# Moving the hidden-activation Strassen terms (slots 1, 2, 3, 5 of `hid`) from GpSimd to the Vector engine, across the up projection and the start of the down projection

A Trainium2 kernel in raw Bass, reviewed for correctness before it was run.

## The reference

~~~python
import math
import jax, jax.numpy as jnp
from jax import lax
import numpy as np
D_MODEL = 2048
BATCH = 1
SEQ = 512
DEPTH = 1
DEC_BATCH = 1
DEC_SEQ = 32
PAST_LEN = 1024
CHUNK = 64
Q_BLOCK = 128
D_MIX = D_MODEL
ATT_WIDTH = D_MIX // 2
ML_WIDTH = D_MIX - ATT_WIDTH
ATT_HEADS = 8
ATT_DV = ATT_WIDTH // ATT_HEADS
ATT_DQK = ATT_DV // 2
ML_HEADS = 8
ML_DK = ML_WIDTH // ML_HEADS
ML_DV = ML_WIDTH // ML_HEADS
CONV_W = 4
D_FF = 4 * D_MODEL
EPS = 1e-6
N_IN = 3 * ATT_WIDTH + 4 * ML_WIDTH + 2 * ML_HEADS
kernel_name = 'hymba_diffattn_mlstm_stream_step'
def rms_norm(x, w):
    xf = x.astype(jnp.float32)
    y = xf * lax.rsqrt(jnp.mean(xf * xf, axis=-1, keepdims=True) + EPS)
    return (y * w.astype(jnp.float32)).astype(x.dtype)
def split_in(h):
    sizes = (ATT_WIDTH,) * 3 + (ML_WIDTH,) * 4 + (ML_HEADS,) * 2
    cuts = [int(c) for c in np.cumsum(sizes)[:-1]]
    return jnp.split(h, cuts, axis=-1)
def causal_conv(u, buf, w, b):
    L = u.shape[1]
    full = jnp.concatenate([buf.astype(u.dtype), u], axis=1)
    acc = b
    for j in range(CONV_W):
        acc = acc + full[:, j:j + L] * w[j]
    return jax.nn.silu(acc), full[:, L:]
def diff_attn_block(q, k, v, lam, mask):
    s = jnp.einsum('bqhcd,bkhcd->bhcqk', q.astype(jnp.float32), k.astype(jnp.float32)) * (ATT_DQK ** -0.5)
    if mask is not None:
        s = jnp.where(mask, s, -jnp.inf)
    p = jax.nn.softmax(s, axis=-1)
    a = p[:, :, 0] - lam * p[:, :, 1]
    return jnp.einsum('bhqk,bkhd->bqhd', a, v.astype(jnp.float32)).astype(v.dtype)
def diff_attn_prompt(q, k, v, lam):
    B, L = q.shape[0], q.shape[1]
    nb = L // Q_BLOCK
    qb = jnp.moveaxis(q.reshape(B, nb, Q_BLOCK, ATT_HEADS, 2, ATT_DQK), 1, 0)
    key_chunk = jnp.arange(L) // CHUNK
    def body(args):
        i, qi = args
        q_chunk = (i * Q_BLOCK + jnp.arange(Q_BLOCK)) // CHUNK
        mask = key_chunk[None, :] <= q_chunk[:, None]
        return diff_attn_block(qi, k, v, lam, mask)
    out = lax.map(body, (jnp.arange(nb), qb))
    return jnp.moveaxis(out, 0, 1).reshape(B, L, ATT_HEADS, ATT_DV)
def mlstm_chunk(carry, inp):
    C, n, m = carry
    q, k, v, ig, lf = inp
    L = q.shape[2]
    b = jnp.cumsum(lf, axis=-1)
    causal = jnp.tril(jnp.ones((L, L), dtype=bool))
    log_d = jnp.where(causal, b[..., :, None] - b[..., None, :] + ig[..., None, :], -jnp.inf)
    log_inter = b + m[..., None]
    m_t = jnp.maximum(log_inter, jnp.max(log_d, axis=-1))
    d = jnp.exp(log_d - m_t[..., None])
    w_inter = jnp.exp(log_inter - m_t)
    qk = jnp.einsum('bhtd,bhsd->bhts', q, k) * d
    num = w_inter[..., None] * jnp.einsum('bhtd,bhde->bhte', q, C) + jnp.einsum('bhts,bhse->bhte', qk, v)
    den = w_inter * jnp.einsum('bhtd,bhd->bht', q, n) + jnp.sum(qk, axis=-1)
    h = num / jnp.maximum(jnp.abs(den), jnp.exp(-m_t))[..., None]
    m_new = m_t[..., -1]
    w_c = jnp.exp(b[..., -1] + m - m_new)
    w_s = jnp.exp(b[..., -1:] - b + ig - m_new[..., None])
    C_new = w_c[..., None, None] * C + jnp.einsum('bhs,bhsd,bhse->bhde', w_s, k, v)
    n_new = w_c[..., None] * n + jnp.einsum('bhs,bhsd->bhd', w_s, k)
    return (C_new, n_new, m_new), h
def mlstm_prompt(carry, q, k, v, ig, lf):
    B, H, L, _ = q.shape
    nc = L // CHUNK
    blk = lambda t: jnp.moveaxis(t.reshape(B, H, nc, CHUNK, *t.shape[3:]), 2, 0)
    carry, h = lax.scan(mlstm_chunk, carry, (blk(q), blk(k), blk(v), blk(ig), blk(lf)))
    return carry, jnp.moveaxis(h, 0, 2).reshape(B, H, L, ML_DV)
def heads(u):
    B, L, _ = u.shape
    return u.reshape(B, L, ML_HEADS, -1).transpose(0, 2, 1, 3).astype(jnp.float32)
def layer(x, l, p, past):
    B, L, _ = x.shape
    xn = rms_norm(x, p['norm1_w'])
    aq, ak, av, mq, mk, mv, mo, mi, mf = split_in(xn @ p['w_in'])
    q = rms_norm(aq.reshape(B, L, ATT_HEADS, 2, ATT_DQK), p['q_norm_w'])
    k = rms_norm(ak.reshape(B, L, ATT_HEADS, 2, ATT_DQK), p['k_norm_w'])
    v = av.reshape(B, L, ATT_HEADS, ATT_DV)
    lam_init = 0.8 - 0.6 * math.exp(-0.3 * l)
    lqk = p['lambda_qk'].astype(jnp.float32)
    lam = jnp.exp(jnp.sum(lqk[0] * lqk[1])) - jnp.exp(jnp.sum(lqk[2] * lqk[3])) + lam_init
    if past is None:
        att = diff_attn_prompt(q, k, v, lam)
        conv_buf = jnp.zeros((B, CONV_W - 1, 2 * ML_WIDTH), x.dtype)
        C0 = jnp.zeros((B, ML_HEADS, ML_DK, ML_DV), jnp.float32)
        n0 = jnp.zeros((B, ML_HEADS, ML_DK), jnp.float32)
        m0 = jnp.zeros((B, ML_HEADS), jnp.float32)
    else:
        k_cache, v_cache, C0, n0, m0, conv_buf = past
        k_all = jnp.concatenate([k_cache.reshape(B, -1, ATT_HEADS, 2, ATT_DQK).astype(k.dtype), k], axis=1)
        v_all = jnp.concatenate([v_cache.astype(v.dtype), v], axis=1)
        att = diff_attn_block(q, k_all, v_all, lam, None)
        C0 = C0.astype(jnp.float32)
        n0 = n0.astype(jnp.float32)
        m0 = m0.astype(jnp.float32)
    att = (rms_norm(att, p['att_norm_w']) * (1.0 - lam_init)).reshape(B, L, ATT_WIDTH).astype(x.dtype)
    qk_c, conv_new = causal_conv(jnp.concatenate([mq, mk], axis=-1), conv_buf, p['conv_w'], p['conv_b'])
    qh = heads(qk_c[..., :ML_WIDTH])
    kh = heads(qk_c[..., ML_WIDTH:]) * (ML_DK ** -0.5)
    vh = heads(mv)
    gates = (jnp.concatenate([mi, mf], axis=-1) + p['b_gates']).astype(jnp.float32)
    ig = gates[..., :ML_HEADS].transpose(0, 2, 1)
    lf = jax.nn.log_sigmoid(gates[..., ML_HEADS:]).transpose(0, 2, 1)
    if past is None:
        (C1, n1, m1), h = mlstm_prompt((C0, n0, m0), qh, kh, vh, ig, lf)
    else:
        (C1, n1, m1), h = mlstm_chunk((C0, n0, m0), (qh, kh, vh, ig, lf))
    h = h.transpose(0, 2, 1, 3)
    o = jax.nn.sigmoid(mo.astype(jnp.float32)).reshape(B, L, ML_HEADS, ML_DV)
    ml = (rms_norm(h, p['ml_norm_w']) * o).reshape(B, L, ML_WIDTH).astype(x.dtype)
    x = x + jnp.concatenate([att, ml], axis=-1) @ p['w_out']
    hn = rms_norm(x, p['norm2_w'])
    x = x + jnp.square(jax.nn.relu(hn @ p['w_up'])) @ p['w_down']
    return x, (k.reshape(B, L, ATT_HEADS, 2 * ATT_DQK), v, C1, n1, m1, conv_new)
def setup_inputs(seed: int = 0) -> dict:
    key = jax.random.key(seed)
    ks = jax.random.split(key, 24)
    nrm = lambda kk, shape, s: s * jax.random.normal(kk, shape, jnp.float32)
    b_gates = jnp.concatenate([nrm(ks[12], (DEPTH, ML_HEADS), 0.1),
                               3.0 + nrm(ks[13], (DEPTH, ML_HEADS), 0.1)], axis=-1)
    return {
        'x_prompt': nrm(ks[0], (BATCH, SEQ, D_MODEL), 1.0),
        'x_sample': nrm(ks[1], (DEC_BATCH, DEC_SEQ, D_MODEL), 1.0),
        'cache_k': nrm(ks[2], (DEPTH, DEC_BATCH, PAST_LEN, ATT_HEADS, 2 * ATT_DQK), 1.0),
        'cache_v': nrm(ks[3], (DEPTH, DEC_BATCH, PAST_LEN, ATT_HEADS, ATT_DV), 1.0),
        'state_C': nrm(ks[4], (DEPTH, DEC_BATCH, ML_HEADS, ML_DK, ML_DV), 0.1),
        'state_n': nrm(ks[5], (DEPTH, DEC_BATCH, ML_HEADS, ML_DK), 0.1),
        'state_m': nrm(ks[6], (DEPTH, DEC_BATCH, ML_HEADS), 0.5),
        'state_conv': nrm(ks[7], (DEPTH, DEC_BATCH, CONV_W - 1, 2 * ML_WIDTH), 1.0),
        'norm1_w': 1.0 + nrm(ks[8], (DEPTH, D_MODEL), 0.02),
        'w_in': nrm(ks[9], (DEPTH, D_MODEL, N_IN), D_MODEL ** -0.5),
        'conv_w': nrm(ks[10], (DEPTH, CONV_W, 2 * ML_WIDTH), CONV_W ** -0.5),
        'conv_b': nrm(ks[11], (DEPTH, 2 * ML_WIDTH), 0.02),
        'b_gates': b_gates,
        'q_norm_w': 1.0 + nrm(ks[14], (DEPTH, ATT_DQK), 0.02),
        'k_norm_w': 1.0 + nrm(ks[15], (DEPTH, ATT_DQK), 0.02),
        'lambda_qk': nrm(ks[16], (DEPTH, 4, ATT_DQK), 0.1),
        'att_norm_w': 1.0 + nrm(ks[17], (DEPTH, ATT_DV), 0.02),
        'ml_norm_w': 1.0 + nrm(ks[18], (DEPTH, ML_DV), 0.02),
        'w_out': nrm(ks[19], (DEPTH, D_MIX, D_MODEL), D_MIX ** -0.5),
        'norm2_w': 1.0 + nrm(ks[20], (DEPTH, D_MODEL), 0.02),
        'w_up': nrm(ks[21], (DEPTH, D_MODEL, D_FF), D_MODEL ** -0.5),
        'w_down': nrm(ks[22], (DEPTH, D_FF, D_MODEL), D_FF ** -0.5),
    }
def reference(x_prompt, x_sample, cache_k, cache_v, state_C, state_n, state_m, state_conv,
              norm1_w, w_in, conv_w, conv_b, b_gates, q_norm_w, k_norm_w, lambda_qk,
              att_norm_w, ml_norm_w, w_out, norm2_w, w_up, w_down):
    yp, ys = x_prompt, x_sample
    sp, ss = [], []
    for l in range(DEPTH):
        p = {'norm1_w': norm1_w[l], 'w_in': w_in[l], 'conv_w': conv_w[l], 'conv_b': conv_b[l],
             'b_gates': b_gates[l], 'q_norm_w': q_norm_w[l], 'k_norm_w': k_norm_w[l],
             'lambda_qk': lambda_qk[l], 'att_norm_w': att_norm_w[l], 'ml_norm_w': ml_norm_w[l],
             'w_out': w_out[l], 'norm2_w': norm2_w[l], 'w_up': w_up[l], 'w_down': w_down[l]}
        yp, st_p = layer(yp, l, p, None)
        ys, st_s = layer(ys, l, p, (cache_k[l], cache_v[l], state_C[l], state_n[l],
                                    state_m[l], state_conv[l]))
        sp.append(st_p)
        ss.append(st_s)
    k_prompt, v_prompt, C_prompt, n_prompt, m_prompt, conv_prompt = [jnp.stack([s[i] for s in sp]) for i in range(6)]
    k_sample, v_sample, C_sample, n_sample, m_sample, conv_sample = [jnp.stack([s[i] for s in ss]) for i in range(6)]
    return (yp, ys, k_prompt, v_prompt, C_prompt, n_prompt, m_prompt, conv_prompt,
            k_sample, v_sample, C_sample, n_sample, m_sample, conv_sample)
_drawn_inputs = setup_inputs
def setup_inputs(seed=0):
    import zlib
    import numpy as np
    out = dict(_drawn_inputs(seed))
    spreads = {}
    factors = {'q_norm_w': 5.559,
     'k_norm_w': 3.015,
     'att_norm_w': 5.625,
     'ml_norm_w': 8.0,
     'norm2_w': 3.427}
    for name, (base, spread) in spreads.items():
        noise = np.random.default_rng([zlib.crc32(name.encode()), seed]).standard_normal(out[name].shape)
        drawn = base * np.exp(spread * noise) if base else spread * noise
        out[name] = __import__('jax').numpy.asarray(drawn.astype(out[name].dtype))
    for name, factor in factors.items():
        out[name] = (out[name] * factor).astype(out[name].dtype)
    return out
~~~

## The kernel before

This version passed the check below.

Parts that the change does not touch are left out, as marked.

~~~python
from contextlib import ExitStack
import concourse.bass as bass
from concourse import mybir
D_MODEL, SEQ, DEC, PAST = 2048, 512, 32, 1024
HEADS, DK, DQK = 8, 128, 64
D_FF = 4 * D_MODEL
CONV_W = 4
EPS = 1e-6
LAM_INIT = 0.2
P = 128
T = SEQ + DEC
HB = T // 2
KT = D_MODEL // P
NCH = SEQ // P
PER_HEAD = 7
MK, MQ, K_, Q_, V_, MV, MO = range(7)
ROUNDS = HEADS * PER_HEAD
HALF = KT // 2
PAIRS = D_FF // P // 2
OUT_PAIRS = KT // 2
STEPS = 2 * PAIRS
EARLY = KT - 2
TWICE = 10
OUT_ORDER = ([(g, kk, kk == 0, kk == EARLY - 1) for g in range(TWICE) for kk in range(EARLY)]
             + [(g, kk, kk == 0, kk == KT - 1) for g in range(TWICE, KT) for kk in range(KT)]
             + [(KT + g, kk, kk == EARLY, kk == KT - 1) for g in range(TWICE) for kk in range(EARLY, KT)])
OUT_MAIN = (len(OUT_ORDER) - TWICE * (KT - EARLY)) // 4
OUT_SHIFT = 4
MIX_FIRST = 3
OUT_ENDS = [[g for i, (g, _, _, end) in enumerate(OUT_ORDER) if end and i // 4 == r] for r in range(4 * KT)]
U_GATES = 0
U_HEAD = 1
U_OUT = U_HEAD + ROUNDS
U_END = U_OUT + KT
QW = 4 * P
QUARTERS = 4 * U_END
PAD = CONV_W - 1
UW = T + 2 * PAD
CW = UW - PAD
CS = SEQ + PAD
SPLIT = [t for h in range(HEADS) for t in (h, HEADS + h)]
OUT_TILE = [8, 9, 10, 0, 1, 2, 3, 4, 5, 6, 11, 12, 13, 14, 15, 7]
X2_ORDER = OUT_TILE[TWICE:] + OUT_TILE[:TWICE]
B1_TILES = max(X2_ORDER.index(t) for t in range(HALF, KT)) + 1
LAST_PLACES = (12, 13, 14, 15)
MIX_LAST = SPLIT[EARLY:]
OTHERS = [i for i in range(2 * KT) if i not in LAST_PLACES]
EARLY_TILES = [t for t in range(KT) if t not in MIX_LAST]
HI_PLACE = {t: i for t, i in zip(MIX_LAST + EARLY_TILES, LAST_PLACES[0:2] + tuple(OTHERS[:EARLY]))}
LO_PLACE = {t: i for t, i in zip(MIX_LAST + EARLY_TILES, LAST_PLACES[2:4] + tuple(OTHERS[EARLY:]))}
X2_FIRST = KT - TWICE
OFF = [0, 128, 384, 768]
AW = 1280
SAMPLE_KQ = 256 + P
ATO = {0: 0, 1: 512, 3: 896, 2: 1024}
SB = (PAST + DEC) // 3
BIG = 1e30
LN_MAX = 2.0 ** 63
GR = 40
S_N1 = 0
S_N2 = S_N1 + KT
S_CW = S_N2 + KT
S_CB = S_CW + 2 * HEADS * CONV_W
S_QN = S_CB + 2 * HEADS
S_KN = S_QN + 1
S_AN = S_KN + 1
S_MN = S_AN + 1
S_BG = S_MN + 1
S_M0 = S_BG + 1
S_SC = S_M0 + 1
S_LQ = S_SC + 2 * HEADS * PAD
S_ALL = S_LQ + 4 * DQK
ACT_LINKS = 6
N_CONSTS = 19
BETWEEN = (4, 9, 13)
GATE_LO = 64
GATE_SLOT = 3
DVE_LINKS = 23
A11, A12, A21, A22 = range(4)
S_1, S_2, S_3 = range(3)
SLOT = (0, 1, 2, 0, 1, 3, 2)
PLACE = (0, 1, 3, 4, 5, 2, 6)
STARTS = (True, True, True, True, False, True, False)
FREE_AFTER = (-3, -2, 0, 1, 2, -1, 3)
LO_AT = (2, 3, 4, 5, 6, 0, 1)
BW = HALF * P
FIRST_LOAD = 35
PLAIN = ((A11, 0, 0, 0), (A11, 0, 1, 2), (A21, 1, 0, 1), (A21, 1, 1, 3),
         (A12, 3, 4, 0), (A22, 2, 4, 1), (A12, 3, 6, 2), (A22, 2, 6, 3))
PLAIN_GROUPS = ((0,), (1,), (2, 3), (4, 5), (6,), (7,))
PLAIN_W = ((A11, 0), (A21, 1), (A12, 3), (A22, 2))
FIRST_HI = {39: 0, 41: 1, 42: 2, 43: 3}
FIRST_LO = {41: 0, 42: 1, 43: 2, 44: 3}
SECOND_LOAD = 45
SECOND_SUM = {48: 0, 50: 1, 52: 2}
FORM_AT = {0: 0, 1: 4, 2: 5, 3: 6, 4: 2, 5: 7, 6: 3}
FORMS_UP = 8
F_BYTES = 2 * 7 * HALF * HB * 4
class Step:
# ... lines 100 to 103 left out
    def __mul__(self, n):
        return Step(self.first * n, self.per * n, self.reg)
    def mod(self, n):
        assert self.per % n == 0
        return self.first % n
# ... lines 109 to 111 left out
def build(nc, xT, wstream, wpairs, smalls, kcT, vc, c0, yT, k_out, v_out, st_out, m_out, conv_out):
    f32, f32r = mybir.dt.float32, mybir.dt.float32r
    ALU, ACT, AX = mybir.AluOpType, mybir.ActivationFunctionType, mybir.AxisListType
    ctx = ExitStack()
    with ctx:
        def sb(name, shape, dt=f32):
            return ctx.enter_context(nc.sbuf_tensor(name, shape, dt))
        def sem(name):
            return ctx.enter_context(nc.semaphore(name))
# ... lines 121 to 126 left out
        with nc.sbuf_tensor("res", [P, KT, T], f32) as res:
            pass
        hid = sb("hid", [P, 2, 8, HB])
        with nc.sbuf_tensor("form_raw", [P, 7, HALF, HB], f32) as form_raw:
            pass
        with (nc.sbuf_tensor("forms_lo", [P, 7, HALF, HB], f32r) as forms_lo,
              nc.sbuf_tensor("forms_hi", [P, 7, HALF, HB], f32r) as forms_hi):
            pass
        with nc.sbuf_tensor("under_t2", [P, 12, HALF, HB], f32):
            with nc.sbuf_tensor("t2_raw", [P, HALF, HB], f32) as t2_raw:
                pass
        with nc.sbuf_tensor("under_forms", [P, F_BYTES // 4], f32):
            with (nc.sbuf_tensor("wa", [P, 4, BW], f32) as wa, nc.sbuf_tensor("ws", [P, 3, BW], f32) as ws,
                  nc.sbuf_tensor("wp_hi", [P, 4, BW], f32r) as wp_hi, nc.sbuf_tensor("wp_lo", [P, 4, BW], f32r) as wp_lo,
                  nc.sbuf_tensor("y_first", [P, HB], f32) as y_first, nc.sbuf_tensor("x_first", [P, HB], f32) as x_first,
                  nc.sbuf_tensor("cbuf", [P, 2, 2, HB], f32) as cbuf):
# ... lines 143 to 148 left out
        with nc.sbuf_tensor("sq_lo", [P, 2, T], f32r) as sq_lo:
# ... lines 150 to 152 left out
        psum = ctx.enter_context(nc.psum_tensor("psum", [P, 8, 512], f32))
# ... lines 154 to 161 left out
        pp = psum[:, 4:8, :]
        y_old = hid[:, 1, 0:4, :]
        bank_y, bank_x, bank_z, bank_4 = (psum[:, i, 0:HB] for i in range(4))
        BANKS = (bank_y, bank_x, bank_z, bank_4, bank_y, bank_x, bank_z)
# ... lines 166 to 173 left out
        hid_dram = nc.dram_tensor("hidden_forms", [PAIRS, P, 7, HB], f32, kind="Internal").ap()
        rows_dram = nc.dram_tensor("gate_rows", [3, HEADS, T], f32, kind="Internal").ap()
# ... lines 176 to 196 left out
        with phase_a:
            def sa(name, shape, dt=f32):
                return phase_a.enter_context(nc.sbuf_tensor(name, shape, dt))
# ... lines 200 to 208 left out
            with nc.sbuf_tensor("big_r", [P, 3, AW], f32r) as big_r:
# ... lines 210 to 274 left out
            c11_done, c12_done, c21_done, c22_done = sem("c11_done"), sem("c12_done"), sem("c21_done"), sem("c22_done")
            relu_ready, squared = sem("relu_ready"), sem("squared")
            term_ready = sem("term_ready")
            hid_stored = [sem(f"hid_stored{i}") for i in range(2)]
            hid_loaded = [sem(f"hid_loaded{i}") for i in range(2)]
# ... lines 280 to 303 left out
            def _(sp):
# ... lines 305 to 377 left out
                sp.wait_ge(yT_stored[1], 16 * (TWICE // 4 * 2 + 4))
            @block.gpsimd
            def _(pool):
                n = [0]
                def const(ins):
                    n[0] += 1
                    ins.then_inc(consts_ready, 1)
                    pool.wait_ge(consts_ready, n[0])
                const(nc.gpsimd.memset(ones, 1.0))
                const(nc.gpsimd.memset(ident[:], 0.0))
                const(nc.gpsimd.memset(blk_r[:].bitcast(f32), 1.0))
                const(nc.gpsimd.memset(v_tok[:, NCH, :], 0.0))
                const(nc.gpsimd.memset(kw_tok[:, NCH, :], 0.0))
                const(nc.gpsimd.memset(v_aug[:, NCH, 0:DK], 0.0))
                const(nc.gpsimd.memset(causal[:], 0.0))
                const(nc.gpsimd.memset(q_s[:], 0.0))
                const(nc.gpsimd.memset(mk_u[:, 0:PAD], 0.0))
                const(nc.gpsimd.memset(mq_u[:, 0:PAD], 0.0))
                const(nc.gpsimd.memset(v_aug[:, :, DK:DK + 1], 1.0))
                const(nc.gpsimd.memset(acc[:], 0.0))
                const(nc.gpsimd.memset(zero_row, 0.0))
                const(nc.gpsimd.memset(lam_sel[0:32, :], 1.0))
                const(nc.gpsimd.memset(eps_col[:], EPS))
                const(nc.gpsimd.affine_select(out=ident[:], in_=ident[:], compare_op=ALU.not_equal, fill=1.0,
                                              base=0, pattern=[[-1, P]], channel_multiplier=1))
                const(nc.gpsimd.memset(blk_r[0:64, 64:128].bitcast(f32), 0.0))
                const(nc.gpsimd.memset(blk_r[64:128, 0:64].bitcast(f32), 0.0))
                const(nc.gpsimd.affine_select(out=causal[:], in_=causal[:], compare_op=ALU.is_ge, fill=BIG,
                                              base=0, pattern=[[1, P]], channel_multiplier=-1))
                assert n[0] == N_CONSTS, n
# ... lines 408 to 423 left out
                def store_head(p):
                    pool.wait_ge(qk_ready, (p + 1).v)
                    dma_after_waits(k_out[bass.ds(p.v, 1)].rearrange("a p n -> p (a n)"), k_T[:], kv_stored)
                    nc.gpsimd.memset(q_lo[64:128, 0, :].bitcast(f32), 0.0)
                    nc.gpsimd.memset(q_lo[0:64, 1, :].bitcast(f32), 0.0).then_inc(q_lo_cleared, 1)
                    pool.dma_start(v_out[bass.ds(p.v, 1)].rearrange("a p n -> p (a n)"), v_T[:]).then_inc(kv_stored, 16)
                    pool.wait_ge(state_ready, (p + 1).v)
                    dma_after_waits(st_out[bass.ds(p.v, 1)].rearrange("a s p n -> p (a s) n"),
                                    state[:, NCH - 1:NCH + 1, :], st_stored)
                def prologue(h):
                    pool.wait_ge(gates_exp, 1)
                    pool.dma_start(rows_dram[0], gates[4][0:HEADS, :]).then_inc(rows_stored, 16)
                    pool.dma_start(rows_dram[1], gates[6][0:HEADS, :]).then_inc(rows_stored, 16)
                    pool.dma_start(rows_dram[2], tmp[0][0:HEADS, :]).then_inc(rows_stored, 16)
                    pool.dma_start(m_out, m_end[:]).then_inc(stored, 16)
                    pool.wait_ge(rows_stored, 48)
                    load_head(Step(0), True)
                def both(h, p):
                    store_head(p)
                    load_head(h, False)
                def reload(n_):
                    pool.wait_ge(mix_lo, n_ + 1)
                    if n_ >= 4:
                        pool.wait_ge(x_reloaded[n_ % 4], 16 * (n_ // 4))
                    pool.dma_start(res[:, SPLIT[n_], :], xT[:, SPLIT[n_], :]).then_inc(x_reloaded[n_ % 4], 16)
                head_steps(prologue, both)
                for n_ in range(EARLY):
                    reload(n_)
                store_head(Step(HEADS - 1))
                for n_ in range(EARLY, KT):
                    reload(n_)
                pool.dma_start(conv_out, conv_sb[:]).then_inc(stored, 16)
                for j in range(KT):
                    if j == 0:
                        pool.wait_ge(acc_clear, 1)
                    if j < X2_FIRST:
                        t = X2_ORDER[j]
                        pool.wait_ge(out_taken, U_OUT + TWICE + j + 1)
                        if j >= 2:
                            pool.wait_ge(x2_first_stored[j % 2], 16 * (j // 2))
                        pool.dma_start(yT[:, t, :], res[:, t, :]).then_inc(x2_first_stored[j % 2], 16)
                    pool.wait_ge(x_sq, KT + j + 1)
                    nc.gpsimd.tensor_tensor(acc[:], acc[:], tmp[j % 3][:], ALU.add).then_inc(x_acc, 1)
                    pool.wait_ge(x_acc, KT + j + 1)
                def hidden_forms(p):
                    b = p.mod(2)
                    h = hid[:, b]
                    pool.wait_ge(squared, (p * 4 + 4).v)
                    nc.gpsimd.tensor_tensor(h[:, 2, :], h[:, 0, :], h[:, 7, :], ALU.subtract).then_inc(term_ready, 1)
                    nc.gpsimd.tensor_tensor(h[:, 3, :], h[:, 7, :], h[:, 6, :], ALU.subtract).then_inc(term_ready, 1)
                    pool.wait_ge(term_ready, (p * 4 + 1).v)
                    nc.gpsimd.tensor_tensor(h[:, 1, :], h[:, 6, :], h[:, 2, :], ALU.add).then_inc(term_ready, 1)
                    pool.wait_ge(term_ready, (p * 4 + 3).v)
                    nc.gpsimd.tensor_tensor(h[:, 5, :], h[:, 4, :], h[:, 1, :], ALU.subtract).then_inc(term_ready, 1)
                    pool.wait_ge(term_ready, (p * 4 + 4).v)
                    pool.dma_start(hid_dram[bass.ds(p.v, 1)].rearrange("a p f t -> p (a f) t"), h[:, 0:7, :]
                                   ).then_inc(hid_stored[b], 16)
                hidden_forms(Step(0))
                up_pairs(pool, hidden_forms)
                def load_hidden(t, first=False):
                    b = t.mod(2)
                    if not first:
                        pool.wait_ge(refill_lo, ((t + (-1)) * 3).v)
                    k = t + (HALF if t.first < PAIRS - HALF else HALF - PAIRS)
                    src = hid_dram[bass.ds(k.v, 1)].rearrange("a p f t -> p (a f) t")
                    pool.dma_start(hid[:, b, 0:7, :], src).then_inc(hid_loaded[b], 16)
                for b in range(2):
                    pool.wait_ge(hid_stored[b], 16 * (PAIRS // 2))
                    load_hidden(Step(b), True)
                def load_sums():
                    o = OUT_PAIRS - 1
                    pool.wait_ge(refill_lo, 3 * (PAIRS - 2))
                    pool.wait_ge(top_added, 16 * (PAIRS - OUT_PAIRS))
                    pool.wait_ge(low_added, 16 * (PAIRS - OUT_PAIRS))
                    pool.dma_start(y_old, yT[:, 2 * o:2 * o + 2, :].rearrange("p a (b t) -> p (a b) t", b=2)
                                   ).then_inc(y_loaded, 16)
                def add_tile(t, o, n, ready, added):
                    pool.wait_ge(ready, (t + (PAIRS + 1)).v)
                    if t.reg is None and t.first == 0:
                        pool.wait_ge(xs_ready, KT)
                    else:
                        pool.wait_ge(added, (t * 16).v)
                    pool.dma_start(yT[:, bass.ds((o * 2 + n).v, 1), :].rearrange("p a t -> p (a t)"),
                                   cbuf[:, n, :, :].rearrange("p b t -> p (b t)"), accum_op=ALU.add).then_inc(added, 16)
                def down_out(t, first_tile):
                    o = t + (-first_tile)
                    add_tile(t, o, 1, c21_done, top_added)
                    if not (t.reg is None and (t.first == 0 or t.first > PAIRS - 3)):
                        load_hidden(t + 1)
                    add_tile(t, o, 0, c12_done, low_added)
                for first_tile in range(0, PAIRS, OUT_PAIRS):
                    begin = first_tile + (2 if first_tile == 0 else 0)
                    end = first_tile + OUT_PAIRS - (2 if first_tile >= PAIRS - 2 * OUT_PAIRS else 0)
                    for t in range(first_tile, begin):
# ... lines 518 to 528 left out
            def _(pe):
# ... lines 530 to 536 left out
                def unit(u, pieces=(None, None), taken=True, slot=None):
                    out = group(u.mod(2) if slot is None else slot)
                    if taken:
                        pe.wait_ge(out_taken, 1 if slot is not None else (u + (-1)).v)
# ... lines 541 to 804 left out
            def _(act):
                def split(q):
                    if q.reg is None and q.first >= QUARTERS:
                        return
                    slot = q.mod(4)
                    act.wait_ge(raw_loaded[slot], (Step(q.first // 4, q.per // 4, q.reg) * 16 + 16).v)
                    if not (q.reg is None and q.first < 4):
# ... lines 812 to 1100 left out
                def square(p, e, slot, done, count):
# ... lines 1102 to 1104 left out
                    else:
                        b = p.mod(2)
                        act.wait_ge(hid_stored[b], (Step(p.first // 2, p.per // 2, p.reg) * 16).v)
                    act.wait_ge(done, count.v)
                    nc.scalar.activation(hid[:, p.mod(2), slot, :], e, ACT.Square).then_inc(squared, 1)
                def copy_y(p):
                    act.wait_ge(product_done, (p * 7 + 1).v)
# ... lines 1112 to 1160 left out
                def refill(t, part):
                    b, s, f = t.mod(2), t.mod(HALF), (slice(0, 3), slice(3, 5), slice(5, 7))[part]
                    act.wait_ge(product_done, ((t + PAIRS) * 7 + (3, 5, 7)[part]).v)
                    act.wait_ge(hid_loaded[b], (Step(t.first // 2 + 1, t.per // 2, t.reg) * 16).v)
                    nc.scalar.activation(forms_hi[:, f, s, :], hid[:, b, f, :], ACT.Copy
                                         ).then_inc(refill_hi, 1)
                def down(t):
# ... lines 1168 to 1188 left out
            def _(dve):
# ... lines 1190 to 1194 left out
                def split(q):
                    if q.reg is None and q.first >= QUARTERS:
                        return
                    slot = q.mod(4)
                    dve.wait_ge(hi_ready, (q + 1).v)
                    nc.vector.tensor_tensor(w_lo[:, slot, :], w_raw[:, slot, :], w_hi[:, slot, :].bitcast(f32),
                                            ALU.subtract).then_inc(lo_ready, 1)
                def split_gate(q):
                    slot = q % 4
                    dve.wait_ge(hi_ready, q + 1)
                    nc.vector.tensor_tensor(gate_lo(w_hi[:, slot, :]), gate_lo(w_raw[:, slot, :]),
                                            gate_hi(w_hi[:, slot, :].bitcast(f32)), ALU.subtract).then_inc(lo_ready, 1)
                def x_tile(k):
                    dve.wait_ge(x_hi, k + 1)
                    nc.vector.scalar_tensor_tensor(out=act_lo(k), in0=res[:, k, :], scalar=sm[:, S_N1 + k:S_N1 + k + 1],
                                                   in1=act_hi(k).bitcast(f32), op0=ALU.mult, op1=ALU.subtract
                                                   ).then_inc(x_lo, 1)
                def x_add(k):
# ... lines 1213 to 1243 left out
                link(nc.vector.scalar_tensor_tensor(out=neg_lam[:], in0=lam4[:, 3:4], scalar=-LAM_INIT, in1=lam4[:, 2:3],
                                                    op0=ALU.add, op1=ALU.subtract))
                link(nc.vector.tensor_copy(lam_sel[32:64, :], neg_lam[32:64, :]))
                def gates_evac():
# ... lines 1248 to 1252 left out
                def gates_scan_stage():
                    z, b, g, M, m = (gates[i][0:HEADS, :] for i in (1, 3, 0, 4, 5))
                    dve.wait_ge(gates_lf, 1)
                    link(nc.vector.scalar_tensor_tensor(out=z, in0=z, scalar=0.0, in1=gates[2][0:HEADS, :],
                                                        op0=ALU.min, op1=ALU.subtract))
                    for c in range(NCH + 1):
                        lo, hi = c * P, min(T, (c + 1) * P)
# ... lines 1260 to 1262 left out
                def gates_max_stage():
                    z, b, g, M, m = (gates[i][0:HEADS, :] for i in (1, 3, 0, 4, 5))
                    link(nc.vector.tensor_tensor(g, g, b, ALU.subtract))
                    for c in range(NCH + 1):
                        lo, hi = c * P, min(T, (c + 1) * P)
# ... lines 1268 to 1274 left out
                OUTS = {K_: k_raw, Q_: q_raw, V_: v_T, MV: mv_T, MO: mo_T}
                def evac(h, n_, slot=None):
                    u = h * PER_HEAD + (U_HEAD + n_)
                    src = group(u.mod(2) if slot is None else slot)
                    if n_ in (MK, MQ) and not (h.reg is None and h.first == 0):
                        dve.wait_ge(conv_ready, (h * 2).v)
# ... lines 1281 to 1295 left out
                def post(p):
# ... lines 1297 to 1325 left out
                    def square_lo(i, high):
                        return nc.vector.tensor_tensor(sq_lo[:, i, :], tmp[i][:], high.bitcast(f32), ALU.subtract)
                    def silu_one(e, n_):
                        dve.wait_ge(conv_exp, (p * 2 + n_).v)
# ... lines 1330 to 1341 left out
                    def s1():
# ... lines 1343 to 1354 left out
                        for m in range(2):
                            h, other = slice(64 * m, 64 * m + 64), slice(64 - 64 * m, 128 - 64 * m)
                            nc.vector.tensor_copy(q_hi[other, m, :], q_hi[h, m, :].bitcast(f32))
                            nc.vector.tensor_tensor(q_lo[h, m, :], q_raw[h, 0:SEQ], q_hi[h, m, :].bitcast(f32), ALU.subtract)
                            last = nc.vector.tensor_tensor(k_split[other, m, :], k_T[h, 0:SEQ], k_split[h, m, :].bitcast(f32),
                                                           ALU.subtract)
                        last.then_inc(qk_lo, 1)
                    def decay_exponents():
# ... lines 1363 to 1425 left out
                    def s7():
                        dve.wait_ge(den_hi_ready, (p + 1).v)
                        nc.vector.tensor_tensor(den_lo, den, den_hi.bitcast(f32), ALU.subtract).then_inc(den_lo_ready, 1)
                        dve.wait_ge(s_scores_done, (p + 1).v)
                        nc.vector.tensor_reduce(s_max[:], pp[0:64, 0:3, 0:SB], axis=AX.XY, op=ALU.max,
# ... lines 1431 to 1500 left out
                def split_mix(n_):
                    t = SPLIT[n_]
                    dve.wait_ge(mix_hi, n_ + 1)
                    nc.vector.tensor_tensor(act_lo(t), res[:, t, :], act_hi(t).bitcast(f32),
                                            ALU.subtract).then_inc(mix_lo, 1)
                def wp_lo_part(p, i):
                    dve.wait_ge(wp_hi_ready, (p * 7 + (PLACE[i] - 2)).v)
                    src = (wa[:, A11, :], ws[:, S_2, :], ws[:, S_1, :], ws[:, S_3, :], wa[:, A12, :], wa[:, A22, :],
                           ws[:, S_2, :])[i]
                    nc.vector.tensor_tensor(wp_lo[:, SLOT[i], :], src, wp_hi[:, SLOT[i], :].bitcast(f32), ALU.subtract
                                            ).then_inc(wp_lo_ready, 1)
                def reused(p, i):
                    if not (p.reg is None and p.first == 1):
                        dve.wait_ge(wp_lo_ready, (p * 7 + (PLACE[i] - 9)).v)
                def form_lo_part(i, n_, src=None):
                    for part in range(2):
                        ks = slice(4 * part, 4 * part + 4)
                        dve.wait_ge(form_hi_ready, 2 * n_ + part + 1)
                        nc.vector.tensor_tensor(form_lo(i)[:, ks, :], (form_lo_raw(i) if src is None else src)[:, ks, :],
                                                form_hi(i)[:, ks, :].bitcast(f32), ALU.subtract).then_inc(form_lo_ready, 1)
                def plain_lo(n_):
                    block, w = PLAIN_W[n_]
                    dve.wait_ge(wp_hi_ready, n_ + 1)
                    nc.vector.tensor_tensor(wp_lo[:, w, :], wa[:, block, :], wp_hi[:, w, :].bitcast(f32), ALU.subtract
                                            ).then_inc(wp_lo_ready, 1)
                def sum_1(p):
# ... lines 1527 to 1564 left out
                            dve.wait_ge(out_taken, U_OUT + g - KT + 1)
                        nc.vector.tensor_tensor(two(res[:, t, :]), group(out_slot(g)), two(res[:, t, :]), ALU.add
                                                ).then_inc(out_taken, 1)
                    if r >= OUT_MAIN and r < 4 * KT - 1:
                        split(Step(4 * U_OUT + r + 4))
                    if r in FIRST_LO:
                        plain_lo(FIRST_LO[r])
                    if r in SECOND_SUM:
                        (sum_1, sum_2, sum_3)[SECOND_SUM[r]](Step(1))
                    if r == 4 * KT - 2:
                        dve.wait_ge(xs_ready, B1_TILES)
                        form_lo_part(0, 0, b11)
                form_lo_part(1, 1, b12)
                nc.vector.tensor_tensor(form_lo_raw(2), b11, b12, ALU.subtract).then_inc(x_term, 1)
                dve.wait_ge(xs_ready, KT)
                dve.wait_ge(quarter_done, 4 * U_END)
                nc.vector.tensor_tensor(form_lo_raw(3), b12, b22, ALU.subtract).then_inc(x_term, 1)
                form_lo_part(4, 2, b21)
                dve.wait_ge(x_term, 2)
                dve.wait_ge(x_acc, 2 * KT)
                nc.vector.tensor_tensor(t2_raw[:], b22, form_lo_raw(2), ALU.add).then_inc(x_term, 1)
                form_lo_part(6, 3, b22)
                dve.wait_ge(x_term, 3)
                nc.vector.tensor_tensor(form_lo_raw(5), b21, t2_raw[:], ALU.subtract).then_inc(x_term, 1)
                def plain_c(a, b, bank, count, done):
                    dve.wait_ge(product_done, count)
                    dve.wait_ge(rstd_ready, 2)
                    nc.vector.scalar_tensor_tensor(out=cbuf[:, a, b, :], in0=bank, scalar=0.0, in1=rstd[:, b * HB:(b + 1) * HB],
                                                   op0=ALU.max, op1=ALU.mult).then_inc(done, 1)
                wp_lo_part(Step(1), 0)
                dve.wait_ge(product_done, 3)
                form_lo_part(1, FORM_AT[1], t2_raw)
                plain_c(0, 0, bank_y, 4, c11_done)
                plain_c(1, 0, bank_x, 5, c21_done)
                form_lo_part(2, FORM_AT[2])
                wp_lo_part(Step(1), 1)
                plain_c(0, 1, bank_z, 6, c12_done)
                wp_lo_part(Step(1), 5)
                wp_lo_part(Step(1), 2)
                plain_c(1, 1, bank_4, 7, c22_done)
                def from_u(p):
                    dve.wait_ge(c12_done, p.v)
                    dve.wait_ge(product_done, (p * 7 + 2).v)
                    dve.wait_ge(y_copied, p.v)
                    nc.vector.tensor_tensor(x_first[:], bank_x, y_first[:], ALU.subtract).then_inc(u_done, 1)
                def c22(p):
                    dve.wait_ge(u_done, p.v)
                    dve.wait_ge(product_done, (p * 7 + 4).v)
                    nc.vector.tensor_tensor(cbuf[:, 1, 0, :], bank_4, x_first[:], ALU.add).then_inc(v_done, 1)
                    dve.wait_ge(v_done, p.v)
                    nc.vector.tensor_tensor(cbuf[:, 1, 1, :], cbuf[:, 1, 0, :], bank_z, ALU.subtract).then_inc(c22_done, 1)
                def c21(p):
                    dve.wait_ge(c22_done, (p + 1).v)
                    dve.wait_ge(product_done, (p * 7 + 6).v)
                    nc.vector.tensor_tensor(cbuf[:, 1, 0, :], cbuf[:, 1, 0, :], bank_x, ALU.add).then_inc(c21_done, 1)
                def c12(p):
                    dve.wait_ge(product_done, (p * 7 + 7).v)
                    nc.vector.tensor_tensor(cbuf[:, 0, 1, :], bank_z, x_first[:], ALU.subtract).then_inc(c12_done, 1)
                def relu(p, c, t, src_done):
                    dve.wait_ge(src_done, (p + 1).v)
                    nc.vector.scalar_tensor_tensor(out=c, in0=c, scalar=0.0, in1=rstd[:, t * HB:(t + 1) * HB],
                                                   op0=ALU.max, op1=ALU.mult).then_inc(relu_ready, 1)
                def up(p):
                    first, end = p.reg is None and p.first == 1, p.reg is None and p.first == PAIRS - 1
                    wp_lo_part(p, 3)
                    if first:
                        form_lo_part(3, FORM_AT[3])
                    from_u(p)
                    wp_lo_part(p, 4)
                    sum_4(p)
                    if first:
                        form_lo_part(5, FORM_AT[5])
                    wp_lo_part(p, 6)
                    dve.wait_ge(squared, (p * 4).v)
                    c22(p)
                    relu(p, cbuf[:, 1, 1, :], 1, c22_done)
                    sum_1(p + 1)
                    if end:
                        form_lo_part(0, FORMS_UP)
                    dve.wait_ge(product_done, (p * 7 + 5).v)
                    nc.vector.scalar_tensor_tensor(out=cbuf[:, 0, 0, :], in0=bank_y, scalar=0.0, in1=rstd[:, 0:HB],
                                                   op0=ALU.max, op1=ALU.mult).then_inc(c11_done, 1)
                    wp_lo_part(p + 1, 0)
                    sum_2(p + 1)
                    if end:
                        form_lo_part(1, FORMS_UP + 1)
                    c21(p)
                    relu(p, cbuf[:, 1, 0, :], 0, c21_done)
                    wp_lo_part(p + 1, 1)
                    wp_lo_part(p + 1, 5)
                    if end:
                        form_lo_part(2, FORMS_UP + 2)
                    c12(p)
                    relu(p, cbuf[:, 0, 1, :], 1, c12_done)
                    wp_lo_part(p + 1, 2)
                    sum_3(p + 1)
                    if end:
                        form_lo_part(3, FORMS_UP + 3)
                up_pairs(dve, up)
                def refill(t, part):
                    b, s, f = t.mod(2), t.mod(HALF), (slice(0, 3), slice(3, 5), slice(5, 7))[part]
                    dve.wait_ge(refill_hi, (t * 3 + (part + 1)).v)
                    lo = LO_AT[f.start]
                    nc.vector.tensor_tensor(forms_lo[:, lo:lo + f.stop - f.start, s, :], hid[:, b, f, :],
                                            forms_hi[:, f, s, :].bitcast(f32), ALU.subtract
                                            ).then_inc(refill_lo, 1)
                def last_down():
                    t, p = Step(PAIRS - 1), Step(2 * PAIRS - 1)
                    old_11, old_12, old_21, old_22 = (y_old[:, i, :] for i in range(4))
                    wp_lo_part(p, 3)
                    from_u(p)
                    wp_lo_part(p, 4)
                    sum_4(p)
                    refill(t + (-1), 2)
                    dve.wait_ge(y_loaded, 16)
                    dve.wait_ge(u_done, 2 * PAIRS - 1)
                    nc.vector.tensor_tensor(old_12, old_12, x_first[:], ALU.subtract)
                    nc.vector.tensor_tensor(old_21, old_21, x_first[:], ALU.add)
                    nc.vector.tensor_tensor(old_22, old_22, x_first[:], ALU.add).then_inc(y_less, 1)
                    dve.wait_ge(y_less, 1)
                    dve.wait_ge(product_done, 14 * PAIRS - 4)
                    nc.vector.tensor_tensor(old_22, old_22, bank_z, ALU.subtract).then_inc(c22_done, 1)
                    dve.wait_ge(c22_done, 2 * PAIRS)
                    dve.wait_ge(top_added, 16 * (PAIRS - 1))
                    dve.wait_ge(product_done, 14 * PAIRS - 3)
                    nc.vector.tensor_tensor(cbuf[:, 1, 1, :], bank_4, old_22, ALU.add).then_inc(v_done, 1)
                    nc.vector.tensor_tensor(old_21, old_21, bank_4, ALU.add).then_inc(y_less, 1)
                    dve.wait_ge(y_less, 2)
                    wp_lo_part(p, 6)
                    dve.wait_ge(low_added, 16 * (PAIRS - 1))
                    dve.wait_ge(product_done, 14 * PAIRS - 2)
                    nc.vector.tensor_tensor(cbuf[:, 0, 0, :], bank_y, old_11, ALU.add).then_inc(c11_done, 1)
                    dve.wait_ge(product_done, 14 * PAIRS - 1)
                    nc.vector.tensor_tensor(cbuf[:, 1, 0, :], bank_x, old_21, ALU.add).then_inc(c21_done, 1)
                    dve.wait_ge(product_done, 14 * PAIRS)
                    nc.vector.tensor_tensor(cbuf[:, 0, 1, :], bank_z, old_12, ALU.add).then_inc(c12_done, 1)
                def down(t):
                    first, end = t.reg is None and t.first == 0, t.reg is None and t.first == PAIRS - 1
                    p = t + PAIRS
                    if end:
                        last_down()
                        return
                    wp_lo_part(p, 3)
                    if first:
                        form_lo_part(4, FORMS_UP + 4)
                    from_u(p)
                    wp_lo_part(p, 4)
                    sum_4(p)
                    if first:
                        form_lo_part(5, FORMS_UP + 5)
                        form_lo_part(6, FORMS_UP + 6)
                    else:
                        refill(t + (-1), 2)
                    wp_lo_part(p, 6)
                    if first:
                        dve.wait_ge(squared, 4 * PAIRS)
                    else:
                        dve.wait_ge(top_added, (t * 16).v)
                    c22(p)
                    refill(t, 0)
                    sum_1(p + 1)
                    if not first:
                        dve.wait_ge(low_added, (t * 16).v)
                    dve.wait_ge(product_done, (p * 7 + 5).v)
                    nc.vector.tensor_copy(cbuf[:, 0, 0, :], bank_y).then_inc(c11_done, 1)
                    wp_lo_part(p + 1, 0)
                    sum_2(p + 1)
                    c21(p)
                    wp_lo_part(p + 1, 1)
                    wp_lo_part(p + 1, 5)
                    refill(t, 1)
                    c12(p)
                    wp_lo_part(p + 1, 2)
                    sum_3(p + 1)
                down_steps(dve, down)
def kernel(x_prompt, x_sample, cache_k, cache_v, state_C, state_n, state_m, state_conv,
           norm1_w, w_in, conv_w, conv_b, b_gates, q_norm_w, k_norm_w, lambda_qk,
           att_norm_w, ml_norm_w, w_out, norm2_w, w_up, w_down):
    import numpy as np
    import concourse.bacc as bacc
    from concourse.bass_utils import run_bass_kernel_spmd
    def host(a):
        return np.asarray(a)
    x = np.concatenate([host(x_prompt)[0], host(x_sample)[0]], axis=0)
    xT = x.T.reshape(KT, P, T).transpose(1, 0, 2)
    def quarters(w):
        k, n = w.shape
        return w.reshape(k // QW, 4, P, n // P, P).transpose(3, 0, 2, 1, 4).reshape(n // P, k // QW, P, QW)
    w = host(w_in)[0]
    gate_w = np.zeros((D_MODEL, P), w.dtype)
    gate_w[:, 0:HEADS] = w[:, ROUNDS * P:ROUNDS * P + HEADS]
    gate_w[:, 32:GR] = w[:, ROUNDS * P + HEADS:]
    gate_w[:, GATE_LO:GATE_LO + GR] = gate_w[:, 0:GR]
    w_heads = quarters(w[:, 0:ROUNDS * P])
    order = [base * HEADS + h for h in range(HEADS) for base in (4, 3, 1, 0, 2, 5, 6)]
    w_o = host(w_out)[0].reshape(KT, P, KT, P)[SPLIT][:, :, OUT_TILE]
    w_o = np.stack([w_o[kk, :, g % KT] for g, kk, _, _ in OUT_ORDER])
    w_o = w_o.reshape(-1, 4, P, P).transpose(0, 2, 1, 3).reshape(-1, P, QW)
    w_h = w_heads[order].reshape(-1, P, QW)
    first = np.stack([quarters(gate_w).reshape(-1, P, QW), w_h[0:4]], axis=1).reshape(-1, P, QW)
    parts = [first, w_h[4:], w_o]
    wstream = np.concatenate(parts, axis=0)
# ... lines 1767 to 1798 left out
    def given(name, a):
        arrays[name] = np.ascontiguousarray(a)
        return nc.dram_tensor(name, a.shape, f32, kind="ExternalInput").ap()
    def wanted(name, shape):
        return nc.dram_tensor(name, shape, f32, kind="ExternalOutput").ap()
# ... lines 1804 to 1820 left out
~~~

## The change

After the four squared activation blocks of a pair land in `hid`, four linear combinations of them are needed before all seven forms are stored to `hidden_forms` in DRAM. The change takes these four `tensor_tensor` instructions off GpSimd, which is slower at two-input elementwise work, and issues them on the Vector engine as `hidden_terms`. Each pair's terms are formed one pair later, at the point in `up(p)` where the Vector engine already waited for the previous pair's squares. The last pair's terms are formed in the first step of the down projection. GpSimd keeps only the store, gated on `term_ready`.

~~~diff
--- before.py
+++ after.py
@@ -468,14 +468,8 @@
                 def hidden_forms(p):
                     b = p.mod(2)
                     h = hid[:, b]
                     pool.wait_ge(squared, (p * 4 + 4).v)
-                    nc.gpsimd.tensor_tensor(h[:, 2, :], h[:, 0, :], h[:, 7, :], ALU.subtract).then_inc(term_ready, 1)
-                    nc.gpsimd.tensor_tensor(h[:, 3, :], h[:, 7, :], h[:, 6, :], ALU.subtract).then_inc(term_ready, 1)
-                    pool.wait_ge(term_ready, (p * 4 + 1).v)
-                    nc.gpsimd.tensor_tensor(h[:, 1, :], h[:, 6, :], h[:, 2, :], ALU.add).then_inc(term_ready, 1)
-                    pool.wait_ge(term_ready, (p * 4 + 3).v)
-                    nc.gpsimd.tensor_tensor(h[:, 5, :], h[:, 4, :], h[:, 1, :], ALU.subtract).then_inc(term_ready, 1)
                     pool.wait_ge(term_ready, (p * 4 + 4).v)
                     pool.dma_start(hid_dram[bass.ds(p.v, 1)].rearrange("a p f t -> p (a f) t"), h[:, 0:7, :]
                                    ).then_inc(hid_stored[b], 16)
                 hidden_forms(Step(0))
@@ -1601,8 +1595,17 @@
                 plain_c(0, 1, bank_z, 6, c12_done)
                 wp_lo_part(Step(1), 5)
                 wp_lo_part(Step(1), 2)
                 plain_c(1, 1, bank_4, 7, c22_done)
+                def hidden_terms(p):
+                    h = hid[:, p.mod(2)]
+                    dve.wait_ge(squared, (p * 4 + 4).v)
+                    nc.vector.tensor_tensor(h[:, 2, :], h[:, 0, :], h[:, 7, :], ALU.subtract).then_inc(term_ready, 1)
+                    nc.vector.tensor_tensor(h[:, 3, :], h[:, 7, :], h[:, 6, :], ALU.subtract).then_inc(term_ready, 1)
+                    dve.wait_ge(term_ready, (p * 4 + 1).v)
+                    nc.vector.tensor_tensor(h[:, 1, :], h[:, 6, :], h[:, 2, :], ALU.add).then_inc(term_ready, 1)
+                    dve.wait_ge(term_ready, (p * 4 + 3).v)
+                    nc.vector.tensor_tensor(h[:, 5, :], h[:, 4, :], h[:, 1, :], ALU.subtract).then_inc(term_ready, 1)
                 def from_u(p):
                     dve.wait_ge(c12_done, p.v)
                     dve.wait_ge(product_done, (p * 7 + 2).v)
                     dve.wait_ge(y_copied, p.v)
@@ -1634,9 +1637,9 @@
                     sum_4(p)
                     if first:
                         form_lo_part(5, FORM_AT[5])
                     wp_lo_part(p, 6)
-                    dve.wait_ge(squared, (p * 4).v)
+                    hidden_terms(p + (-1))
                     c22(p)
                     relu(p, cbuf[:, 1, 1, :], 1, c22_done)
                     sum_1(p + 1)
                     if end:
@@ -1722,8 +1725,10 @@
                         dve.wait_ge(top_added, (t * 16).v)
                     c22(p)
                     refill(t, 0)
                     sum_1(p + 1)
+                    if first:
+                        hidden_terms(Step(PAIRS - 1))
                     if not first:
                         dve.wait_ge(low_added, (t * 16).v)
                     dve.wait_ge(product_done, (p * 7 + 5).v)
                     nc.vector.tensor_copy(cbuf[:, 0, 0, :], bank_y).then_inc(c11_done, 1)
~~~

## The check

The check is the build for the chip, then a run in the instruction-level simulator with its race detector on. The run must end, and the outputs must be finite and agree with the reference within bounds. The ways it can end:

A. it passes
B. a data race: two accesses to the same memory (SBUF, PSUM or DRAM) that nothing orders, a PSUM bank conflict among them
C. a semaphore race: a wait that different increments can meet, or an increment or clear that is not ordered with a wait and can change what the wait sees
D. deadlock or hang: instructions wait on each other for ever, whether the build finds the cycle, the simulator stops, or the run times out
E. NaN or inf turns up in an output or on the way
F. wrong values: finite, but they differ from the reference by more than the check allows
G. a read of memory that was never written or still holds another tile's data, or an access out of bounds
H. the build refuses the kernel: no space, an operand or instruction that the hardware rules do not allow, or a check of the builder such as low-precision accumulation
I. the chip stops the program with an error

## The review, before the run

**Cross-engine order at the up/down seam (highest risk).** `PAIRS` is 8192/128/2 = 32. `up_pairs(dve, up)` covers p = 1..31, as its `end` test `p.first == PAIRS - 1` shows. Each `up(p)` now calls `hidden_terms(p + (-1))`, so pairs 0..30 are formed there and `term_ready` reaches 31·4 = 124. Pair 31 is formed only in `down(Step(0))`, by `hidden_terms(Step(PAIRS - 1))`, after `c22(p)`, `refill(t, 0)` and `sum_1(p + 1)`.

Chain of waits at that point:
- **Vector:** `refill(t, 0)` with t = 0 waits `refill_hi` ≥ 1. `hidden_terms(31)` stands behind it in the same in-order queue.
- **Scalar:** the `refill_hi` increment shown is in its `refill`. For t = 0 it first waits `hid_loaded[0]` ≥ 16·(0//2+1) = 16.
- **GpSimd:** `hid_loaded[0]` is incremented by `load_hidden(Step(0), True)`. In program order that follows `up_pairs(pool, hidden_forms)`, whose last trip is `hidden_forms(31)`.
- **GpSimd again:** `hidden_forms(31)` waits `term_ready` ≥ 31·4+4 = 128, while the count stands at 124.
- The four missing increments come from `hidden_terms(31)` on Vector, behind the `refill` wait.

The cycle is Vector → Scalar → GpSimd → Vector. The first load needs only pair 8 (`k = t + HALF`) and buffer 0, but that does not help. GpSimd cannot pass the blocked wait to reach it. The wait `hid_stored[0]` ≥ 256 concerns only even pairs, but it too lies after `hidden_forms(31)`. Before the change GpSimd formed pair 31 itself once `squared` reached 128, so it never needed Vector past its last `relu`. The terms would have to precede `refill(t, 0)`, for instance right after `dve.wait_ge(squared, 4 * PAIRS)`.

**Progress within the up loop.** `hidden_terms(p-1)` waits `squared` ≥ 4(p-1)+4 = 4p, exactly the wait it replaced. Those squares depend on relus of `up(p-1)`, already issued. Scalar's squares of p need the store of p-2, whose terms were formed in `up(p-1)`. No cycle here.

**`term_ready` counts.** There are four increments per pair from one in-order engine. The wait 4p+1 covers slot 2, 4p+3 covers slot 1, and the store's 4p+4 covers all four. Same-engine read-after-write is guarded by these waits. No other increment is seen to meet them.

**`hid` reuse.** Scalar's `square` waits `hid_stored[b]` before overwriting a buffer. Vector writes slots 1, 2, 3, 5 only after `squared`, so it inherits that order. Vector's reads of slots 0, 4, 6, 7 finish before `term_ready` reaches 4p+4, which gates the DMA. Safe.

**`hid` over `res`.** `hid` is allocated after `res` is released and appears to share its bytes. The first writes were ordered through `squared` on GpSimd and are ordered through the same semaphore on Vector. Vector's own earlier reads of the x blocks have to be ordered before them too. The p < 2 branch of `square` is not shown, so a small doubt remains.

**`cbuf` reuse.** `c22(p)` still follows `squared` ≥ 4p, now inside `hidden_terms`. In the first down step `squared` ≥ 128 still precedes it. Safe.

**Indices, shapes and operands.** `p + (-1)` keeps `per`, and `mod(2)` is already used on the same loop steps by `hidden_forms`. All operands are [128, 272] f32 in SBUF from partition 0, which Vector accepts. The arithmetic is unchanged, so numerics are not at issue.

**Least trusted place:** `if first: hidden_terms(Step(PAIRS - 1))` placed after `refill(t, 0)` in Vector's `down`.

Chances: A 3%, B 2%, C 1%, D 91%, E 0.5%, F 1%, G 0.5%, H 0.5%, I 0.5%.

Forecast: D.

## The result

The version deadlocked.

~~~text
DeadlockException: Deadlock detected!
simulate(): machine quiescent with 7 timeline(s) still parked — deadlock:
  core 0 I-10455: parked on SemWait { wait: SyncWait { sync_type: semaphore, id: 226, ant_name: Some("wp_lo_ready"), wait_mode: sem_ge_imm, wait_value: Some(229), wait_reg: None }, receive_overhead_ns: 12 }
  core 0 I-13045: parked on SemWait { wait: SyncWait { sync_type: semaphore, id: 240, ant_name: Some("hid_loaded0"), wait_mode: sem_ge_imm, wait_value: Some(16), wait_reg: None }, receive_overhead_ns: 8 }
  core 0 I-13047: parked on DeviceAcquire { device: Engine { engine: Activation, component: WAIT_STAGE }, role: OTHER, parts: DeviceParts { mask: 65535, mode: 0 } }
  core 0 I-16676: parked on SemWait { wait: SyncWait { sync_type: semaphore, id: 242, ant_name: Some("refill_hi"), wait_mode: sem_ge_imm, wait_value: Some(1), wait_reg: None }, receive_overhead_ns: 7 }
  core 0 I-16679: parked on DeviceAcquire { device: Engine { engine: DVE, component: WAIT_STAGE }, role: OTHER, parts: DeviceParts { mask: 65535, mode: 0 } }
  core 0 I-18101: parked on SemWait { wait: SyncWait { sync_type: semaphore, id: 226, ant_name: Some("wp_lo_ready"), wait_mode: sem_ge_reg, wait_value: None, wait_reg: Some("SP_tmp_229") }, receive_overhead_ns: 0 }
  core 0 I-636: parked on SemWait { wait: SyncWait { sync_type: semaphore, id: 237, ant_name: Some("term_ready"), wait_mode: sem_ge_imm, wait_value: Some(128), wait_reg: None }, receive_overhead_ns: 8 }
  Core 0: DVE waits for ACT, ACT waits for PL, PL waits for DVE.
  The program has branches, so an instruction said to be still to come may never run.
  Core 0: DVE is stuck at I-16676 (TensorTensor, kernel.py:1671): refill_hi (Sem242) is 0 and must be >= 1. ACT I-13045 (Activation, kernel.py:1159) would add 1, but ACT is stuck at it; 68 more instructions would add to it.
  Core 0: ACT is stuck at I-13045 (Activation, kernel.py:1159): hid_loaded0 (Sem240) is 0 and must be >= 16. PL I-638 (DMACopy, kernel.py:483) would add 16, but comes 1 instruction after I-636, where PL is stuck; 6 more instructions would add to it.
  Core 0: PL is stuck at I-636 (DMACopy, kernel.py:473): term_ready (Sem237) is 124 and must be >= 128. DVE I-16682 (TensorTensor, kernel.py:1602) would add 1, but comes 3 instructions after I-16676, where DVE is stuck; 3 more instructions would add to it.
[cut]
~~~

## The repair

A later version passed the same check. Against the failing version:

~~~diff
--- before.py
+++ after.py
@@ -1718,22 +1718,22 @@
                         form_lo_part(6, FORMS_UP + 6)
                     else:
                         refill(t + (-1), 2)
                     wp_lo_part(p, 6)
                     if first:
                         dve.wait_ge(squared, 4 * PAIRS)
                     else:
                         dve.wait_ge(top_added, (t * 16).v)
                     c22(p)
+                    if first:
+                        hidden_terms(Step(PAIRS - 1))
                     refill(t, 0)
                     sum_1(p + 1)
-                    if first:
-                        hidden_terms(Step(PAIRS - 1))
                     if not first:
                         dve.wait_ge(low_added, (t * 16).v)
                     dve.wait_ge(product_done, (p * 7 + 5).v)
                     nc.vector.tensor_copy(cbuf[:, 0, 0, :], bank_y).then_inc(c11_done, 1)
                     wp_lo_part(p + 1, 0)
                     sum_2(p + 1)
                     c21(p)
                     wp_lo_part(p + 1, 1)
                     wp_lo_part(p + 1, 5)
~~~

## Why

The fault is where the last pair's terms are issued on the Vector engine. In the first down step, `if first:` / `hidden_terms(Step(PAIRS - 1))` stands after `refill(t, 0)`, and `refill(t, 0)` needs something that GpSimd does only after those terms exist.

**Code order on each engine at the seam (`PAIRS` = 32)**
- **Vector**, in `down` with t = 0: `c22(p)`, then `refill(t, 0)`, `sum_1(p + 1)`, `hidden_terms(Step(PAIRS - 1))`.
- **Scalar**, in its own `refill` for t = 0: `act.wait_ge(hid_loaded[b], ...)` with value 16·(0 + 1) = 16, then the activation that increments `refill_hi`.
- **GpSimd**: `up_pairs(pool, hidden_forms)`, whose last trip is pair 31, then the `for b in range(2):` loop whose `load_hidden(Step(b), True)` increments `hid_loaded[b]`.

**Who waits for whom**
- `up(p)` runs for p = 1 to 31 and calls `hidden_terms(p + (-1))`. That covers pairs 0 to 30 and leaves `term_ready` at 31·4 = 124.
- GpSimd's store of pair 31 waits for 31·4 + 4 = 128. The tool prints "term_ready (Sem237) is 124 and must be >= 128".
- The load that would raise `hid_loaded0` comes behind that store in GpSimd's order, so Scalar stays at "hid_loaded0 (Sem240) is 0 and must be >= 16".
- Scalar therefore never raises `refill_hi`, and Vector stops in `refill(t, 0)` at "refill_hi (Sem242) is 0 and must be >= 1".
- The four missing increments of `term_ready` are on Vector, behind that wait. The tool places the first of them "3 instructions after I-16676".

Two more parked timelines wait for `wp_lo_ready`, one for the immediate 229 and one for a register whose value is not printed (`SP_tmp_229` is its name). The printed Vector calls give 4 from `plain_lo`, 4 for `Step(1)`, 31·7 = 217 in `up`, and 3 in `down` before the stop, which is 228. The 229th is `wp_lo_part(p + 1, 0)`, after the blocked `refill`. These waiters are victims and are outside the cycle. The "DeviceAcquire" entries for Activation and DVE name the wait stages of the two stuck engines.

The data itself has no cycle. With t = 0 the load reads pair 0 + `HALF` = 8, which was stored long before, into buffer 0, while pair 31 uses buffer 1. Only program order on the two queues ties that load to pair 31.

**The repair** moves the same two lines to just after `c22(p)`, ahead of `refill(t, 0)`. The diff holds nothing else.

It is a cure. In the failing run Vector had already passed everything that now stands before the call. That includes `dve.wait_ge(squared, 4 * PAIRS)`, which is also the wait inside `hidden_terms(Step(31))`. So `term_ready` reaches 128 without `refill_hi`, GpSimd stores pair 31 and issues the loads, Scalar refills, and Vector's `refill(t, 0)` can complete. The passing run confirms it.

The move to the Vector engine and the calls inside `up(p)` were not at fault, since the repair keeps them. The runs do not settle whether the move saves time, nor whether a call directly after the `squared` wait, before `c22(p)`, would also pass (not run).

## On a chip

Yes, it would hang on a chip: the three waits come from the program's own instruction order and semaphore counts, and the "Debugging Trainium Hangs" page of the Trainium skill lists an unsatisfiable set of semaphore waits as a cause of kernel hangs. No chip run is shown.

## The review in hindsight

The forecast was right, and so was the cycle. The deciding step was to count `term_ready` to the end of the up loop (31 trips, 124) and set it against the store's wait of 128. The review then asked what Vector must pass before it can issue the missing four.

That led through `refill_hi` and `hid_loaded[0]` to `load_hidden(Step(0), True)`, which GpSimd reaches only after `hidden_forms(31)`. The tool later printed the same three semaphores and the same values for `term_ready`.

The proposed fix, directly after `dve.wait_ge(squared, 4 * PAIRS)`, is one call earlier than the repair that passed. Both stand ahead of `refill(t, 0)`, which is the property that matters; the review's own placement was not run. No real flaw shows in the review's other checks: each place it called safe stayed as it was in the version that passed.

## What to carry to other kernels

When work moves from one engine to another, list what the new engine waits for before it reaches that work, and check whether any of those waits depends on the old engine getting past the result. An instruction queue served in order can close a cycle even where the data has none, as here, where the blocked load read a pair stored long before, into a buffer that pair 31 does not use. Look hardest at the leftover trip outside a shifted loop: delaying each pair by one step put the last pair into the next phase, where the code issued it behind that phase's first refill.
